# A change to a kernel

A Trainium2 kernel in Tile for eight cores. Each change is traced through the code before it is run; then its result is given, and at the end why.

## The inputs

From the reference program:

~~~python
D_MODEL = 1024
BATCH = 1
SEQ = 1024
DEPTH = 1
CHUNK = 64
Q_BLOCK = 128
PLE_DIM = 256
ROPE_THETA = 10000.0
DA_HEADS = 4
DA_QK_DIM = 64
DA_V_DIM = 128
DA_QK_W = DA_HEADS * 2 * DA_QK_DIM
DA_V_W = DA_HEADS * DA_V_DIM
ML_HEADS = 4
ML_DIM = 128
ML_W = ML_HEADS * ML_DIM
ML_CONV = 4
D_FF = 2816
FF_CONV = 3
EPS = 1e-6
IN_SIZES = (DA_QK_W, DA_QK_W, DA_V_W, 2 * ML_W, ML_W, ML_W, 2 * ML_HEADS, D_MODEL, D_MODEL)
N_IN = DA_QK_W * 2 + DA_V_W + 2 * ML_W + ML_W + ML_W + 2 * ML_HEADS + 2 * D_MODEL
kernel_name = "diffattn_mlstm_gated_hybrid_block"
_first_inputs = setup_float32
_narrow_inputs = setup_float32
~~~

The reference program's inputs, by name, type and shape, before any split over the cores:

~~~text
x: bfloat16 [1, 1024, 1024]
p: bfloat16 [1, 1, 1024, 256]
norm1_g: bfloat16 [1, 1024]
w_in: bfloat16 [1, 1024, 5640]
b_if: bfloat16 [1, 8]
conv_m_w: bfloat16 [1, 4, 1024]
lam_q1: bfloat16 [1, 64]
lam_k1: bfloat16 [1, 64]
lam_q2: bfloat16 [1, 64]
lam_k2: bfloat16 [1, 64]
da_norm_g: bfloat16 [1, 128]
ml_norm_g: bfloat16 [1, 128]
w_ya: bfloat16 [1, 512, 1024]
w_yb: bfloat16 [1, 512, 1024]
w_o: bfloat16 [1, 1024, 1024]
norm2_g: bfloat16 [1, 1024]
w_up: bfloat16 [1, 1024, 5632]
conv_f_w: bfloat16 [1, 3, 2816]
conv_f_b: bfloat16 [1, 2816]
w_down: bfloat16 [1, 2816, 1024]
w_ple: bfloat16 [1, 256, 1024]
w_pg: bfloat16 [1, 1024, 1024]
final_g: bfloat16 [1024]
~~~

## The kernel

This version passes the check below.

~~~python
import math
import numpy as np
import ml_dtypes
from concourse import mybir
import concourse.bass as bass
ACT = mybir.ActivationFunctionType
OP = mybir.AluOpType
AX = mybir.AxisListType
BF = mybir.dt.bfloat16
F32 = mybir.dt.float32
RG = [list(range(8))]
ALL8 = ("core_a", "core_b", "hbm")
EPS = 1e-6
NEG = -1.0e30
def input_shard_spec():
    return {"x": (None, ("core_a", "core_b", "hbm"), None)}
def _bf(a):
    return np.ascontiguousarray(a).astype(ml_dtypes.bfloat16)
def _tables():
    inv = 10000.0 ** (-np.arange(0, 64, 2, dtype=np.float64) / 64)
    ang = np.arange(1024)[None, :] * inv[np.arange(128) % 32][:, None]
    cs = np.concatenate([np.cos(ang), np.sin(ang)], axis=1).astype(np.float32)
    cb = np.zeros((8, 128, 128 + 64 + 128 + 256 + 2))
    for c in range(8):
        j, cb_ = (c + 1) % 2, cb[c]
        cb_[:, 577] = 1.0 if c else 0.0
        for p in range(128):
            if p % 64 < 32:
                cb_[p + 32, p] = -1.0
            else:
                cb_[p - 32, p] = 1.0
        s = np.arange(128)[:, None]
        t = np.arange(64)[None, :]
        cb_[:, 128:192] = np.where(s <= 64 * j + t, 0.0, NEG)
        cb_[0, 192:256] = 1
        cb_[1, 256:320] = 1
        for g in range(2):
            for q in range(4):
                if q > 2 * g + j:
                    cb_[g, 320 + q * 64:320 + (q + 1) * 64] = NEG
    triu = (np.arange(128)[:, None] <= np.arange(128)[None, :])
    cf = np.concatenate([triu, np.eye(128)], axis=1).astype(np.float32)
    return cs, _bf(cb), cf
def kernel(tc, ins, outs):
    nc = tc.nc
    out = outs[0][0]
    V, S, T, G = nc.vector, nc.scalar, nc.tensor, nc.gpsimd
    SY = nc.sync
    pid = nc.partition_id()
    hid = pid // 2
    jid = (pid + 1) % 2
    t_cs, t_cb, t_cf = _tables()
    I32 = mybir.dt.int32
    NE = 4
    def bc(ap, shape, axis):
        return ap.unsqueeze(axis).broadcast_to(shape)
    def exchange(dst, src, repeat=None, rearrange=None, stream=None, behind=None):
        kw = dict(stream=stream) if stream is not None else {}
        with tc.collective(replica_groups=RG, shared_outs=[dst], sems=1, **kw) as cc:
            (r,) = cc.sems
            a = dict(repeat=repeat) if repeat else dict(rearrange=rearrange)
            inc = cc.remote_dma_broadcast_einops(dst, src, remote_sem=r, **a)
            if behind:
                send = next(i for i in reversed(nc.cur_bb.bb.instructions) if "RemoteDMABroadcast" in type(i).__name__ or "Trigger" in type(i).__name__)
                with tc.issue_after(send):
                    behind()
            cc.wait_inc(r, inc, acquire=[dst])
    AG = "R p f -> S p R f"
    A2A = "R p S f -> S p R f"
    with (
        tc.tile_pool(name="cst", bufs=1) as cst,
        tc.tile_pool(name="pw", bufs=1) as pw,
    ):
        ms = tc.manual_schedule(engines={mybir.EngineType.SP})
        ms.__enter__()
        s1m = tc.tile_pool(name="s1", bufs=1)
        s1 = s1m.__enter__()
        pms = []
        def psum(name, bufs):
            m = tc.tile_pool(name=name, bufs=bufs, space=bass.MemoryType.PSUM)
            pms.append(m)
            return m.__enter__()
        wka = s1.tile([128, 8, 128], BF, name="wka")
        wv = s1.tile([128, 8, 264], BF, name="wv")
        W = {"qa": s1.tile([128, 8, 128], BF, name="wqa")}
        cs = s1.tile([128, 2, 1024], F32, name="cs")
        W["km"] = s1.tile([128, 8, 128], BF, name="wkm")
        W["qm"] = s1.tile([128, 8, 128], BF, name="wqm")
        zk = s1.tile([128, 1028], BF, name="zk")
        zq = s1.tile([128, 1028], BF, name="zq")
        dg = s1.tile([128, 8, 128], BF, name="dg")
        for n in ("om", "ga", "gb"):
            W[n] = s1.tile([128, 8, 128], BF, name="w" + n)
        psc = psum("psc", 3)
        pmm = psum("pmm", 2)
        ptr = psum("ptr", 2)
        psm = psum("psm", 1)
        x = ins["x"][0]
        xt = cst.tile([128, 1024], BF, name="xt")
        SY.dma_start(out=xt[:], in_=x)
        ident = cst.tile([128, 128], BF, name="ident")
        SY.dma_start(out=ident[:], in_=nc.inline_tensor(_bf(np.eye(128)), name="c_id")[:])
        g1b = s1.tile([128, 1024], BF, name="g1b")
        SY.dma_start(out=g1b[:], in_=ins["norm1_g"][0].partition_broadcast(128))
        w_in = ins["w_in"][0].rearrange("(k p) n -> p k n", p=128)
        SY.dma_start(out=wka[:], in_=w_in[:, :, bass.ds(hid * 128 + 512, 128)])
        def more(*ns):
            for n in ns:
                c = dict(qa=hid * 128, km=hid * 128 + 2048, qm=hid * 128 + 1536, om=hid * 128 + 3072, ga=pid * 128 + 3592, gb=pid * 128 + 4616)[n]
                SY.dma_start(out=W[n][:], in_=w_in[:, :, bass.ds(c, 128)])
        more("qa")
        SY.dma_start(out=wv[:, :, 256:264], in_=w_in[:, :, 3584:3592])
        cb = cst.tile([128, 578], BF, name="cb")
        SY.dma_start(out=cb[:], in_=nc.inline_tensor(t_cb, name="c_cb")[bass.ds(pid, 1)].rearrange("o p f -> (o p) f"))
        rotm, mmask, indt, dmask = cb[:, 0:128], cb[:, 128:192], cb[0:2, 192:320], cb[0:2, 320:576]
        bif = s1.tile([128, 8], BF, name="bif")
        SY.dma_start(out=bif[:], in_=ins["b_if"][0].partition_broadcast(128))
        lamt = s1.tile([1, 4, 64], BF, name="lamt")
        for n, k in enumerate(("lam_q1", "lam_k1", "lam_q2", "lam_k2")):
            SY.dma_start(out=lamt[:, n, :], in_=ins[k][:, :])
        cf = s1.tile([128, 256], F32, name="cf")
        SY.dma_start(out=cf[:], in_=nc.inline_tensor(t_cf, name="c_cf")[:])
        triut, idf = cf[:, 0:128], cf[:, 128:256]
        cosk, sink = cs[:, 0, :], cs[:, 1, :]
        onesf = cst.tile([128, 128], F32, name="onesf")
        V.memset(onesf[:], 1.0)
        onesbb = cst.tile([128, 128], BF, name="onesbb")
        V.memset(onesbb[:], 1.0)
        RS = 1.0 / 16
        def rsqrt(y, x, n):
            t = cst.tile([128, 132], F32, name="rsq_t", bufs=1) if n > 4 else cst.tile([128, 4], F32, name="rsq_s", bufs=4)
            t = t[:, 0:n]
            V.tensor_scalar(y.bitcast(I32), x.bitcast(I32), -0.5, 1597463007.0, OP.mult, OP.add)
            for c in (-3.0, -12.0):
                if n == 1:
                    V.scalar_tensor_tensor(t, y, x, y, OP.mult, OP.mult)
                else:
                    V.tensor_tensor(t, y, x, OP.mult)
                    V.tensor_tensor(t, t, y, OP.mult)
                V.scalar_tensor_tensor(y, t, c, y, OP.add, OP.mult)
        junk = s1.tile([128, 1024], BF, name="junk", tag="P0", bufs=2)
        ss = s1.tile([128, 1], F32, name="ss1")
        S.activation(ss[:], onesf[:, 0:1], ACT.Square)
        S.activation(junk[:], xt[:], ACT.Square, scale=1.0 / 32, accum_out=ss[:])
        hm = s1.tile([128, 1040], BF, name="hm")
        ptx = psm.tile([128, 512], F32, name="sm")
        for k in range(8):
            T.matmul(ptx[:, 2 * k:2 * k + 2], xt[:, k * 128:(k + 1) * 128], ident[:, 126:128], start=True, stop=True)
        xg = []
        for c in range(2):
            t = s1.tile([128, 512], F32, name="xg", tag="P1", bufs=2)
            V.tensor_tensor(t[:], xt[:, c * 512:(c + 1) * 512], g1b[:, c * 512:(c + 1) * 512], OP.mult)
            xg.append(t)
        V.tensor_scalar(ss[:], ss[:], EPS, 256.0, OP.add, OP.mult)
        rs1 = s1.tile([128, 1], F32, name="rs1")
        rsqrt(rs1[:], ss[:], 1)
        hs = s1.tile([128, 1024], BF, name="hs", tag="Wc", bufs=2)
        pt = ptr.tile([128, 8, 128], BF, name="pt")
        V.tensor_scalar(hs[:, 0:512], xg[0][:], rs1[:], None, OP.mult)
        S.mul(hs[:, 512:1024], xg[1][:], rs1[:])
        for k in range(8):
            T.transpose(pt[:, k, :], hs[:, k * 128:(k + 1) * 128], ident[:])
        V.tensor_copy(hm[:, 0:512], pt[:, 0:4, :].rearrange("p k t -> p (k t)"))
        S.copy(hm[:, 512:1024], pt[:, 4:8, :].rearrange("p k t -> p (k t)"))
        S.copy(hm[:, 1024:1040], ptx[:, 0:16])
        NV = 106
        vrows = s1.tile([NV, 128], BF, name="vrows")
        def small_loads():
            G.dma_start(out=vrows[96:100, :], in_=ins["conv_m_w"][0][:, bass.ds(hid * 128, 128)])
            G.dma_start(out=vrows[100:104, :], in_=ins["conv_m_w"][0][:, bass.ds(hid * 128 + 512, 128)])
            G.dma_start(out=vrows[104:105, :], in_=ins["da_norm_g"][:, :])
            G.dma_start(out=vrows[105:106, :], in_=ins["ml_norm_g"][:, :])
            G.dma_start(out=vrows[0:66, :], in_=ins["conv_f_w"][0].rearrange("t (c p) -> (t c) p", p=128))
            G.dma_start(out=vrows[66:88, :], in_=ins["conv_f_b"][0].rearrange("(c p) -> c p", p=128))
            G.dma_start(out=vrows[88:96, :], in_=ins["norm2_g"][0].rearrange("(c p) -> c p", p=128))
        hTx = s1.tile([128, 8, 1040], BF, name="hT")
        hT = hTx[:, :, 0:1024].rearrange("p r (k t) -> p r k t", t=128)
        exchange(hTx[:], hm[:], repeat=AG, behind=small_loads)
        V.tensor_copy(cs[0:1, 0, 0:1], hm[0:1, 0:1])
        SY.dma_start(out=cs[:].rearrange("p a b -> p (a b)"), in_=nc.inline_tensor(t_cs, name="c_cs")[:])
        SY.dma_start(out=wv[:, :, 0:128], in_=w_in[:, :, bass.ds(hid * 128 + 1024, 128)])
        SY.dma_start(out=wv[:, :, 128:256], in_=w_in[:, :, bass.ds(hid * 128 + 2560, 128)])
        more("km", "qm")
        more("om", "ga", "gb")
        pp = cst.tile([128, 256], BF, name="pp")
        SY.dma_start(out=pp[0:64, :], in_=ins["p"][0, 0][bass.ds(pid * 128 + 64, 64), :])
        SY.dma_start(out=pp[64:128, :], in_=ins["p"][0, 0][bass.ds(pid * 128, 64), :])
        wy = pw.tile([128, 8, 1024], BF, name="wy")
        G.tensor_copy(wy[0:1, 0, 0:1], hTx[0:1, 0, 0:1])
        SY.dma_start(out=wy[:, 0:4, :], in_=ins["w_ya"][0].rearrange("(k p) n -> p k n", p=128))
        SY.dma_start(out=wy[:, 4:8, :], in_=ins["w_yb"][0].rearrange("(k p) n -> p k n", p=128))
        wo = pw.tile([128, 8, 1024], BF, name="wo")
        SY.dma_start(out=wo[:], in_=ins["w_o"][0].rearrange("(k p) n -> p k n", p=128))
        w_up = ins["w_up"][0].rearrange("(k p) n -> p k n", p=128)
        wff = []
        def ffload(pool, g, tag, after=None):
            u = pool.tile([128, 2, 8, 256], BF, name=f"wu{g}", tag=f"wu{tag}")
            if after is not None:
                G.tensor_copy(u[0:1, 0, 0, 0:1], after[0:1, 0, 0:1])
            SY.dma_start(out=u[:, 0], in_=w_up[:, :, g * 256:(g + 1) * 256])
            SY.dma_start(out=u[:, 1], in_=w_up[:, :, 2816 + g * 256:2816 + (g + 1) * 256])
            d = pool.tile([128, 2, 1024], BF, name=f"wd{g}", tag=f"wd{tag}")
            SY.dma_start(out=d[:], in_=ins["w_down"][0][g * 256:(g + 1) * 256, :].rearrange("(k p) n -> p k n", p=128))
            wff.append((u, d))
        for g in range(NE):
            ffload(pw, g, g)
        fgb = cst.tile([128, 1024], BF, name="fgb")
        SY.dma_start(out=fgb[:], in_=ins["final_g"][:].partition_broadcast(128))
        kT = s1.tile([128, 1024], BF, name="kT")
        qT = s1.tile([128, 512], BF, name="qT")
        vA = s1.tile([128, 8, 2, 130], BF, name="vA")
        V.memset(vA[:, :, :, 128:130], 1.0)
        V.memset(zk[:, 0:3], 0.0)
        V.memset(zq[:, 0:3], 0.0)
        def all_tok(k, c):
            return hT[:, 4 * c:4 * c + 4, k, :]
        def own_tok(k):
            return hT[:, :, k, :].rearrange("p b (j i) -> p b j i", j=2)[:, :, bass.ds(jid, 1), :].rearrange("p b j i -> p b (j i)")
        def own_cols(ap):
            return ap.rearrange("p (b j i) -> p b j i", j=2, i=64)[:, :, bass.ds(jid, 1), :].rearrange("p b j i -> p b (j i)")
        def scb():
            return psc.tile([128, 512], F32, name="sc")
        def proj1(w, rhs):
            p = pmm.tile([128, 512], F32, name="mm")
            for k in range(8):
                T.matmul(p[:], w[:, k, :], rhs(k), start=(k == 0), stop=(k == 7))
            return p
        xT = cst.tile([128, 8, 132], BF, name="xT")
        pt = ptr.tile([128, 8, 128], BF, name="pt")
        for k in range(8):
            T.transpose(pt[:, k, :], xt[:, k * 128:(k + 1) * 128], ident[:])
        S.copy(xT[:, :, 0:64], pt[:, :, 64:128])
        S.copy(xT[:, :, 66:130], pt[:, :, 0:64])
        V.tensor_scalar(xT[:, :, 64:66], hTx[:, bass.ds((pid + 7) % 8, 1), 1024:1040].rearrange("p o (k t) -> p (o k) t", t=2), cb[:, 576:578].bitcast(F32), None, OP.mult)
        p = pmm.tile([128, 512], F32, name="mm")
        for _ in range(13):
            T.matmul(p[:], hm[:, 0:128], hm[:, 0:512], start=True, stop=True)
        pks = []
        for c in range(2):
            p = scb()
            for k in range(8):
                T.matmul(p[:], wka[:, k, :], all_tok(k, c), start=(k == 0), stop=(k == 7))
            pks.append(p)
        for c in range(2):
            sl = slice(c * 512, (c + 1) * 512)
            zb = s1.tile([128, 512], BF, name="zb", bufs=2)
            S.copy(zb[:], pks[c][:])
            pr = scb()
            T.matmul(pr[:], rotm, zb[:], start=True, stop=True)
            t1 = s1.tile([128, 512], F32, name="t1", tag="P0", bufs=2)
            t2 = s1.tile([128, 512], F32, name="t2", tag="P1", bufs=2)
            V.tensor_tensor(t1[:], pks[c][:], cosk[:, sl], OP.mult)
            V.tensor_tensor(t2[:], pr[:], sink[:, sl], OP.mult)
            V.tensor_tensor(kT[:, sl], t1[:], t2[:], OP.add)
        pq = proj1(W["qa"], own_tok)
        zb = s1.tile([128, 512], BF, name="zb", bufs=2)
        S.copy(zb[:], pq[:])
        pr = pmm.tile([128, 512], F32, name="mm")
        T.matmul(pr[:], rotm, zb[:], start=True, stop=True)
        t1 = s1.tile([128, 512], F32, name="t1", tag="P0", bufs=2)
        t2 = s1.tile([128, 512], F32, name="t2", tag="P1", bufs=2)
        def by8(ap):
            return ap.rearrange("p (b i) -> p b i", i=64)
        V.tensor_tensor(by8(t1[:]), by8(pq[:]), own_cols(cosk), OP.mult)
        V.tensor_tensor(by8(t2[:]), by8(pr[:]), own_cols(sink), OP.mult)
        V.tensor_tensor(qT[:], t1[:], t2[:], OP.add)
        oD = cst.tile([128, 8, 66], BF, name="oD")
        V.memset(oD[:, 0, 64:66], 0.0)
        oM = cst.tile([128, 8, 66], BF, name="oM")
        V.memset(oM[:, 0, 64:66], 0.0)
        def da_tile(u):
            ext = 256 * (u + 1)
            W = []
            cuts = [(c0, min(ext, c0 + 512)) for c0 in range(0, ext, 512)]
            ls = s1.tile([128, 2, 2], F32, name="ls2", bufs=2)
            for m in range(2):
                qs = qT[64 * m:64 * m + 64, u * 128:(u + 1) * 128]
                mx = s1.tile([128, 2], F32, name="mx", bufs=3)
                ps = []
                for i, (c0, c1) in enumerate(cuts):
                    p = scb()
                    T.matmul(p[:, 0:c1 - c0], qs, kT[64 * m:64 * m + 64, c0:c1], start=True, stop=c1 != ext)
                    if c1 == ext:
                        T.matmul(p[:, c1 - c0 - 256:c1 - c0], indt, dmask, start=False, stop=True)
                    V.tensor_reduce(mx[:, i:i + 1], p[:, 0:c1 - c0], AX.X, OP.max)
                    ps.append(p)
                nm = s1.tile([128, 1], F32, name="nm", bufs=3)
                if len(cuts) == 2:
                    V.tensor_scalar(nm[:], mx[:, 0:1], mx[:, 1:2], -0.125, OP.max, OP.mult)
                else:
                    V.tensor_scalar(nm[:], mx[:, 0:1], -0.125, None, OP.mult)
                P = s1.tile([128, 1024], BF, name=f"P{m}", bufs=2)
                for i, (c0, c1) in enumerate(cuts):
                    S.activation(P[:, c0:c1], ps[i][:, 0:c1 - c0], ACT.Exp, bias=nm[:], scale=0.125, accum_out=ls[:, i, m:m + 1])
                W.append(P)
            return u, ext, W, ls
        def da_mix(u, ext, W, ls):
            rsum = ls[:, 0, :]
            if u >= 2:
                V.tensor_tensor(rsum, rsum, ls[:, 1, :], OP.add)
            r1 = s1.tile([128, 1], F32, name="r1", bufs=2)
            V.reciprocal(r1[:], rsum[:, 1:2])
            V.scalar_tensor_tensor(r1[:], rsum[:, 0:1], nlam[:], r1[:], OP.mult, OP.mult)
            Wc = s1.tile([128, 1024], BF, name="Wc", bufs=2)
            V.scalar_tensor_tensor(Wc[:, 0:ext], W[1][:, 0:ext], r1[:], W[0][:, 0:ext], OP.mult, OP.add)
            return u, ext, Wc, rsum
        def da_out(u, ext, Wc, rsum):
            nk = ext // 128
            pt = ptr.tile([128, 8, 128], BF, name="pt")
            for kb in range(nk):
                T.transpose(pt[:, kb, :], Wc[:, kb * 128:(kb + 1) * 128], ident[:])
            WT = s1.tile([128, 8, 128], BF, name="WT", bufs=2)
            S.copy(WT[:, 0:nk, :], pt[:, 0:nk, :])
            pO = scb()
            for kb in range(nk):
                T.matmul(pO[:, 0:128], WT[:, kb, :], vA[:, kb, 0, 0:128], start=(kb == 0), stop=(kb == nk - 1))
            sq = s1.tile([128, 128], F32, name="sqda")
            ss = s1.tile([128, 1], F32, name="ssda", bufs=2)
            S.activation(sq[:], pO[:, 0:128], ACT.Square, scale=1.0 / math.sqrt(128.0), accum_out=ss[:])
            e2 = s1.tile([128, 1], F32, name="e2", bufs=2)
            V.scalar_tensor_tensor(e2[:], rsum[:, 0:1], EPS, rsum[:, 0:1], OP.mult, OP.mult)
            V.tensor_tensor(ss[:], ss[:], e2[:], OP.add)
            rsqrt(e2[:], ss[:], 1)
            ao = s1.tile([128, 128], BF, name="ao", bufs=2)
            V.tensor_scalar(ao[:], pO[:, 0:128], e2[:], RS, OP.mult, OP.mult)
            pa = ptr.tile([128, 8, 128], BF, name="pt")
            T.transpose(pa[:, 0, :], ao[:], ident[:])
            S.mul(oD[:, 2 * u:2 * u + 2, 0:64], pa[:, 0, :].rearrange("p (s i) -> p s i", s=2), gda[:])
        with tc.high_priority():
            d3 = da_tile(3)
        gl = s1.tile([128, 8, 8], F32, name="gl")
        for t in range(8):
            p = pmm.tile([128, 512], F32, name="mm")
            for k in range(8):
                lastv = T.matmul(p[:, 0:264], hT[:, t, k, :], wv[:, k, :], start=(k == 0), stop=(k == 7))
            S.copy(vA[:, t, :, 0:128], p[:, 0:256].rearrange("p (a e) -> p a e", a=2))
            lastg = V.tensor_tensor(gl[:, t, :], p[:, 256:264], bif[:], OP.add)
        with tc.issue_after(lastv.ins):
            vec = cst.tile([128, NV], F32, name="vec")
            pv = ptr.tile([128, 1024], BF, name="pt")
            T.transpose(pv[:, 0:NV], vrows[:], ident[0:NV, 0:NV])
            V.tensor_copy(vec[:], pv[:, 0:NV])
            gda = cst.tile([128, 1], F32, name="gda")
            V.tensor_scalar(gda[:], vec[:, 104:105], 0.8, None, OP.mult)
            gmlh = cst.tile([128, 1], F32, name="gmlh")
            V.tensor_scalar(gmlh[:], vec[:, 105:106], 0.5, None, OP.mult)
            for t in range(8):
                V.tensor_scalar(dg[:, t, :], ident[:], vec[:, 96 + t:97 + t], None, OP.mult)
            lp = s1.tile([1, 2, 64], F32, name="lp")
            V.tensor_tensor(lp[:, 0, :], lamt[:, 0, :], lamt[:, 1, :], OP.mult)
            V.tensor_tensor(lp[:, 1, :], lamt[:, 2, :], lamt[:, 3, :], OP.mult)
            ls = s1.tile([1, 2], F32, name="ls")
            V.tensor_reduce(ls[:], lp[:], AX.X, OP.add)
            le = s1.tile([1, 2], F32, name="le")
            S.activation(le[:], ls[:], ACT.Exp)
            nl = s1.tile([1, 1], F32, name="nl")
            V.tensor_tensor(nl[:], le[:, 1:2], le[:, 0:1], OP.subtract)
            V.tensor_scalar(nl[:], nl[:], -0.2, None, OP.add)
            pl = psm.tile([128, 512], F32, name="sm")
            T.matmul(pl[:, 0:1], onesf[0:1, :], nl[:], start=True, stop=True)
            nlam = cst.tile([128, 1], F32, name="nlam")
            V.tensor_copy(nlam[:], pl[:, 0:1])
        a_sb = s1.tile([128, 8], F32, name="a_sb")
        Wt = s1.tile([128, 8, 64], BF, name="Wt")
        wkb = s1.tile([128, 8], F32, name="wkb")
        dec = s1.tile([128, 8], F32, name="dec")
        wie = s1.tile([128, 2, 4], F32, name="wie")
        gi = s1.tile([128, 8], F32, name="gi")
        gf = s1.tile([128, 8], F32, name="gf")
        with tc.high_priority():
            V.tensor_copy(gi[:], gl[:, :, bass.ds(hid, 1)].rearrange("p t o -> p (t o)"))
            V.tensor_copy(gf[:], gl[:, :, bass.ds(hid + 4, 1)].rearrange("p t o -> p (t o)"))
            na = s1.tile([128, 8], F32, name="na")
            V.scalar_tensor_tensor(na[:], gf[:], -1.0, gf[:], OP.mult, OP.min)
            ex = s1.tile([128, 8], F32, name="ex")
            S.activation(ex[:], na[:], ACT.Exp)
            sp = s1.tile([128, 8], F32, name="sp")
            S.activation(sp[:], ex[:], ACT.Ln, bias=1.0)
            lf = s1.tile([128, 8], F32, name="lf")
            V.scalar_tensor_tensor(lf[:], gf[:], 0.0, sp[:], OP.min, OP.subtract)
            LP = s1.tile([128, 9], F32, name="LP")
            V.memset(LP[:, 0:1], 0.0)
            V.tensor_tensor_scan(LP[:, 1:9], onesf[:, 0:8], lf[:], 0.0, OP.mult, OP.add)
            pb = psm.tile([128, 512], F32, name="sm")
            T.matmul(pb[:, 0:8], triut, lf[:], start=True, stop=False)
            T.matmul(pb[:, 0:8], onesf[:], LP[:, 0:8], start=False, stop=True)
            V.tensor_tensor(a_sb[:], gi[:], pb[:, 0:8], OP.subtract)
            Bs = s1.tile([128, 8], F32, name="Bs")
            V.tensor_copy(Bs[:], pb[:, 0:8])
            pr = psm.tile([128, 512], F32, name="sm")
            T.matmul(pr[0:8, 0:128], a_sb[:], idf, start=True, stop=True)
            T.matmul(pr[0:8, 128:256], Bs[:], idf, start=True, stop=True)
            ab8 = s1.tile([8, 256], F32, name="ab8")
            V.tensor_copy(ab8[:], pr[0:8, 0:256])
            m8 = s1.tile([8, 128], F32, name="m8")
            V.tensor_tensor_scan(m8[:], ab8[:, 0:128], ab8[:, 0:128], 0.0, OP.max, OP.max)
            pr = psm.tile([128, 512], F32, name="sm")
            T.matmul(pr[0:1, 0:8], m8[:, 127:128], idf[0:8, 0:8], start=True, stop=True)
            mc = s1.tile([1, 9], F32, name="mc")
            V.memset(mc[:, 0:1], 0.0)
            V.tensor_tensor_scan(mc[:, 1:9], onesf[0:1, 0:8], pr[0:1, 0:8], 0.0, OP.mult, OP.max)
            pr = psm.tile([128, 512], F32, name="sm")
            T.matmul(pr[0:8, 0:1], mc[:, 0:8], onesf[0:1, 0:1], start=True, stop=True)
            T.matmul(pr[:, 8:17], onesf[0:1, :], mc[:], start=True, stop=True)
            mcb = s1.tile([128, 17], F32, name="mcb")
            V.tensor_copy(mcb[0:8, 9:10], pr[0:8, 0:1])
            V.tensor_copy(mcb[:, 0:9], pr[:, 8:17])
            dk = s1.tile([128, 2, 8], F32, name="dk")
            V.tensor_tensor(dk[:, 0], mcb[:, 0:8], mcb[:, 1:9], OP.subtract)
            V.tensor_tensor(dk[:, 1], a_sb[:], mcb[:, 1:9], OP.subtract)
            S.activation(dec[:], dk[:, 0], ACT.Exp)
            S.activation(wkb[:], dk[:, 1], ACT.Exp)
            mown = s1.tile([8, 64], F32, name="mown")
            V.tensor_scalar(mown[:], m8[:, bass.ds(jid * 64, 64)], mcb[0:8, 9:10], None, OP.max)
            mdi = s1.tile([8, 8, 64], F32, name="mdi")
            V.tensor_tensor(mdi[:], bc(mown[:], [8, 8, 64], 1), bc(idf[0:8, 0:8], [8, 8, 64], 2), OP.mult)
            pM = psm.tile([128, 512], F32, name="sm")
            T.matmul(pM[:], onesf[0:8, :], mdi[:].rearrange("o b i -> o (b i)"), start=True, stop=True)
            wa = s1.tile([128, 4, 132], F32, name="wa", tag="hh")
            wa = wa[:].rearrange("p a b -> p (a b)")[:, 0:512].rearrange("p (b i) -> p b i", i=64)
            V.tensor_tensor(wa, bc(a_sb[:], [128, 8, 64], 2), by8(pM[:]), OP.subtract)
            G.tensor_tensor(wa, wa, bc(mmask, [128, 8, 64], 1), OP.add)
            S.activation(Wt[:], wa, ACT.Exp)
            u = s1.tile([8, 2, 64], F32, name="u8")
            V.tensor_scalar(u[:, 0], mown[:], mcb[0:8, 9:10], -1.0, OP.subtract, OP.mult)
            V.scalar_tensor_tensor(u[:, 1], mown[:], -1.0, ab8[:, bass.ds(jid * 64 + 128, 64)], OP.mult, OP.subtract)
            V.tensor_scalar(u[:, 1], u[:, 1], math.log(4.0 * math.sqrt(128.0)), 40.0, OP.add, OP.min)
            S.activation(u[:], u[:], ACT.Exp)
            pr = psm.tile([128, 512], F32, name="sm")
            for bb in range(2):
                for q in range(2):
                    T.matmul(pr[64 * bb:64 * bb + 64, 4 * q:4 * q + 4], u[:, q, :], idf[0:8, bb:8:2], start=True, stop=True)
            V.tensor_copy(wie[:].rearrange("p a b -> p (a b)"), pr[:, 0:8])
        for z, n in ((zk, "km"), (zq, "qm")):
            for c in range(2):
                p = proj1(W[n], lambda k: all_tok(k, c))
                S.copy(z[:, 3 + c * 512:515 + c * 512], p[:])
        kc = s1.tile([128, 1024], BF, name="kc", tag="g1b")
        qc = s1.tile([128, 8, 64], BF, name="qc")
        for c in range(2):
            p = pmm.tile([128, 512], F32, name="mm")
            for t in range(4):
                T.matmul(p[:], dg[:, 4 + t, :], zk[:, c * 512 + t:c * 512 + t + 512], start=(t == 0), stop=(t == 3))
            tk = s1.tile([128, 512], BF, name="tk", bufs=2)
            S.activation(tk[:], p[:], ACT.Tanh, scale=0.5)
            V.scalar_tensor_tensor(kc[:, c * 512:(c + 1) * 512], tk[:], 1.0, p[:], OP.add, OP.mult)
        p = pmm.tile([128, 512], F32, name="mm")
        for t in range(4):
            T.matmul(p[:], dg[:, t, :], own_cols(zq[:, t:t + 1024]), start=(t == 0), stop=(t == 3))
        tk = s1.tile([128, 512], BF, name="tk", bufs=2)
        S.activation(tk[:], p[:], ACT.Tanh, scale=0.5)
        V.scalar_tensor_tensor(qc[:].rearrange("p b i -> p (b i)"), tk[:], 1.0, p[:], OP.add, OP.mult)
        po = proj1(W["om"], own_tok)
        to = s1.tile([128, 512], BF, name="tk", bufs=2)
        S.activation(to[:], po[:], ACT.Tanh, scale=0.5)
        so = s1.tile([128, 512], BF, name="so")
        V.tensor_scalar(so[:], to[:], 1.0, gmlh[:], OP.add, OP.mult)
        KW = s1.tile([128, 1040], BF, name="KW", tag="hm")[:, 0:1024].rearrange("p (b t) -> p b t", t=128)
        SW = s1.tile([128, 8, 64], BF, name="SW")
        hh = s1.tile([128, 4, 132], F32, name="hh")
        def ml_head():
            pKT = ptr.tile([128, 8, 128], BF, name="pt")
            for b in range(8):
                T.transpose(pKT[:, b, :], kc[:, b * 128:(b + 1) * 128], ident[:])
            V.tensor_tensor(KW, pKT[:], bc(wkb[:], [128, 8, 128], 2), OP.mult)
            pS = psm.tile([128, 512], F32, name="sm")
            for b in range(8):
                T.matmul(pS[:, b * 64:(b + 1) * 64], kc[:, b * 128:(b + 1) * 128], qc[:, b, :], start=True, stop=True)
            V.tensor_tensor(SW[:], by8(pS[:]), Wt[:], OP.mult)
        Cb = s1.tile([128, 8, 130], BF, name="Cb")
        V.memset(Cb[:, 0, :], 0.0)
        def ml_state():
            prev = None
            for b0 in range(0, 7, 3):
                pc = scb()
                for b in range(b0, min(7, b0 + 3)):
                    o = (b - b0) * 129
                    T.matmul(pc[:, o:o + 129], KW[:, b, :], vA[:, b, 1, 0:129], start=True, stop=True)
                    C = s1.tile([128, 129], F32, name="C", bufs=3)
                    if prev is None:
                        V.tensor_copy(C[:], pc[:, o:o + 129])
                    else:
                        V.scalar_tensor_tensor(C[:], prev[:], dec[:, b:b + 1], pc[:, o:o + 129], OP.mult, OP.add)
                    S.copy(Cb[:, b + 1, 0:129], C[:])
                    prev = C
        def ml_pair(pr):
            pi = scb()
            for bb in range(2):
                b = 2 * pr + bb
                T.matmul(pi[64 * bb:64 * bb + 64, 0:129], SW[:, b, :], vA[:, b, 1, 0:129], start=True, stop=True)
                T.matmul(pi[64 * bb:64 * bb + 64, 129:258], qc[:, b, :], Cb[:, b, 0:129], start=True, stop=True)
            et = s1.tile([128, 129], F32, name="et", bufs=2)
            S.mul(et[:], pi[:, 129:258], wie[:, 0, pr:pr + 1])
            V.tensor_tensor(hh[:, pr, 0:129], et[:], pi[:, 0:129], OP.add)
        def ml_tail():
            D = s1.tile([128, 4], F32, name="D")
            den = hh[:, :, 128]
            V.scalar_tensor_tensor(D[:], den, -1.0, den, OP.mult, OP.max)
            V.tensor_tensor(D[:], D[:], wie[:, 1, :], OP.max)
            D2 = s1.tile([128, 4], F32, name="D2")
            V.scalar_tensor_tensor(D2[:], D[:], EPS, D[:], OP.mult, OP.mult)
            mv = s1.tile([128, 4, 2], F32, name="mv")
            for pr in range(4):
                st = s1.tile([128, 6], F32, name="st", bufs=2)
                V.bn_stats(st[:], hh[:, pr, 0:128])
                V.bn_aggr(mv[:, pr, :], st[:])
            V.tensor_tensor(D2[:], mv[:, :, 1], D2[:], OP.add)
            V.tensor_scalar(D2[:], D2[:], 256.0, None, OP.mult)
            rsqrt(D[:], D2[:], 4)
            ph = ptr.tile([128, 8, 128], BF, name="pt")
            for pr in range(4):
                hmn = s1.tile([128, 128], BF, name="hmn", bufs=2)
                V.tensor_scalar(hmn[:], hh[:, pr, 0:128], mv[:, pr, 0:1], D[:, pr:pr + 1], OP.subtract, OP.mult)
                T.transpose(ph[:, pr, :], hmn[:], ident[:])
            V.tensor_tensor(oM[:, :, 0:64], ph[:, 0:4, :].rearrange("p a (s i) -> p (a s) i", s=2), by8(so[:]), OP.mult)
            V.tensor_copy(oM[:, 1:8, 64:66], oM[:, 0:7, 62:64])
        gst = cst.tile([128, 8, 2, 130], BF, name="gst")
        gs = [gst[:, :, n, :] for n in range(2)]
        def merge_gate(n, w, c):
            p = proj1(w, lambda k: all_tok(k, c))
            d = gs[n][:, 4 * c:4 * c + 4, :]
            v = p[:].rearrange("p (b j i) -> p b j i", j=2, i=64)
            S.activation(d[:, :, 0:64], v[:, :, 1, :], ACT.Tanh, scale=0.5)
            S.activation(d[:, :, 66:130], v[:, :, 0, :], ACT.Tanh, scale=0.5)
        rD = cst.tile([128, 8, 66], BF, name="rD")
        rM = cst.tile([128, 8, 66], BF, name="rM")
        rgt = cst.tile([128, 8, 2, 130], BF, name="rgt")
        rg = [rgt[:, :, n, :] for n in range(2)]
        with tc.high_priority():
            m3 = da_mix(*d3)
            d2 = da_tile(2)
            da_out(*m3)
            ml_head()
            m2 = da_mix(*d2)
            d1 = da_tile(1)
            da_out(*m2)
            ml_state()
            ml_pair(0)
            ml_pair(1)
            m1 = da_mix(*d1)
            d0 = da_tile(0)
            da_out(*m1)
            ml_pair(2)
            ml_pair(3)
            m0 = da_mix(*d0)
            da_out(*m0)
            ml_tail()
            V.tensor_copy(oD[:, 1:8, 64:66], oD[:, 0:7, 62:64])
        for n in range(2):
            for c in range(2):
                merge_gate(n, W["ga" if n == 0 else "gb"], c)
            V.memset(gs[n][:, 0, 64:66], 0.0)
            V.tensor_copy(gs[n][:, 1:8, 64:66], gs[n][:, 0:7, 62:64])
        exchange(rM[:], oM[:], rearrange=A2A, stream="m")
        exchange(rD[:], oD[:], rearrange=A2A, stream="d")
        exchange(rgt[:].rearrange("p r n f -> p r (n f)"), gst[:].rearrange("p s n f -> p s (n f)"), rearrange=A2A, stream="g")
        for m in reversed(pms):
            m.__exit__(None, None, None)
        s1m.__exit__(None, None, None)
        with (
            tc.tile_pool(name="late", bufs=1, reuse_waits="tile") as late,
            tc.tile_pool(name="pb", bufs=6, space=bass.MemoryType.PSUM) as pb,
            tc.tile_pool(name="pd", bufs=2, space=bass.MemoryType.PSUM) as pd,
        ):
            NL = 9
            for g in range(NE, NL):
                ffload(late, g, g, rgt[:, :, 0, :] if g == NE + 2 else None)
            wple = late.tile([128, 2, 1024], BF, name="wple")
            SY.dma_start(out=wple[:], in_=ins["w_ple"][0].rearrange("(k p) n -> p k n", p=128))
            def bank():
                return pb.tile([128, 512], F32, name="b")
            def dbank():
                return pd.tile([128, 512], F32, name="d")
            def w130(t):
                return t[:, 0:390].rearrange("p (d t) -> p d t", t=130)
            dsl = [(0, 3), (3, 6), (6, 8)]
            ys = []
            for w0, r in ((0, rD), (4, rM)):
                rv = r[:].rearrange("p (h j) f -> p h (j f)", j=2)
                bs = []
                for lo, hi in dsl:
                    b = bank()
                    for d in range(lo, hi):
                        for h in range(4):
                            T.matmul(b[:, (d - lo) * 130:(d - lo + 1) * 130], wy[:, w0 + h, d * 128:(d + 1) * 128], rv[:, h, 0:130], start=(h == 0), stop=(h == 3))
                    bs.append(b)
                ys.append(bs)
            pT = cst.tile([128, 2, 128], BF, name="pT")
            ph = pd.tile([128, 1024], BF, name="d")
            for k in range(2):
                T.transpose(ph[:, k * 128:(k + 1) * 128], pp[:, k * 128:(k + 1) * 128], ident[:])
            S.copy(pT[:].rearrange("p k t -> p (k t)"), ph[:, 0:256])
            mg = late.tile([128, 8, 130], BF, name="mg")
            for i, (lo, hi) in enumerate(dsl):
                m1 = late.tile([128, 3, 130], BF, name="m1", bufs=2)
                m2 = late.tile([128, 3, 130], BF, name="m2", bufs=2)
                n = hi - lo
                V.scalar_tensor_tensor(m1[:, 0:n], rg[0][:, lo:hi, :], 1.0, w130(ys[0][i])[:, 0:n], OP.add, OP.mult)
                V.scalar_tensor_tensor(m2[:, 0:n], rg[1][:, lo:hi, :], 1.0, w130(ys[1][i])[:, 0:n], OP.add, OP.mult)
                V.tensor_tensor(mg[:, lo:hi, :], m1[:, 0:n], m2[:, 0:n], OP.add)
            wpg = pw.tile([128, 8, 1024], BF, name="wpg", tag="wy")
            SY.dma_start(out=wpg[:], in_=ins["w_pg"][0].rearrange("(k p) n -> p k n", p=128))
            ob = [dbank(), dbank(), bank()]
            for d in range(8):
                for k in range(8):
                    T.matmul(ob[d // 3][:, (d % 3) * 130:(d % 3) * 130 + 130], wo[:, k, d * 128:(d + 1) * 128], mg[:, k, :], start=(k == 0), stop=(k == 7))
            x1 = late.tile([128, 8, 132], F32, name="x1")
            x1b = late.tile([128, 8, 132], BF, name="x1b")
            sqs = late.tile([128, 8, 130], BF, name="sqs")
            for i, (lo, hi) in enumerate(dsl):
                n = hi - lo
                V.scalar_tensor_tensor(x1[:, lo:hi, 0:130], w130(ob[i])[:, 0:n], 0.5, xT[:, lo:hi, 0:130], OP.mult, OP.add)
                V.tensor_tensor(x1b[:, lo:hi, 0:130], x1[:, lo:hi, 0:130], bc(vec[:, 88 + lo:88 + hi], [128, n, 130], 2), OP.mult)
                S.activation(sqs[:, lo:hi, :], x1[:, lo:hi, 0:130], ACT.Square, scale=1.0 / 32)
            pss = bank()
            for k in range(8):
                T.matmul(pss[:, 0:130], onesbb[:], sqs[:, k, :], start=(k == 0), stop=(k == 7))
            rsb = late.tile([128, 132], F32, name="rsb")
            se = late.tile([128, 130], F32, name="se")
            V.tensor_scalar(se[:], pss[:, 0:130], EPS, 256.0, OP.add, OP.mult)
            rsqrt(rsb[:, 0:130], se[:], 130)
            def two(ap):
                return ap.rearrange("p (s i) -> p s i", i=66)[:, :, 0:64]
            rs2 = late.tile([128, 128], BF, name="rs2")
            V.tensor_copy(rs2[:].rearrange("p (s i) -> p s i", s=2), two(rsb[:]))
            dn = [dbank(), dbank()]
            def up(g):
                wu, wd = wff[g]
                pa = bank()
                pg_ = bank()
                for t in range(2):
                    for k in range(8):
                        T.matmul(pa[:, t * 130:(t + 1) * 130], wu[:, 0, k, t * 128:(t + 1) * 128], x1b[:, k, 0:130], start=(k == 0), stop=(k == 7))
                for t in range(2):
                    for k in range(8):
                        T.matmul(pg_[:, t * 128:(t + 1) * 128], wu[:, 1, k, t * 128:(t + 1) * 128], two(x1b[:, k, :]), start=(k == 0), stop=(k == 7))
                ab = late.tile([128, 2, 132], BF, name="ab", bufs=3)
                V.tensor_tensor(ab[:, :, 2:132], pa[:, 0:260].rearrange("p (t n) -> p t n", t=2), bc(rsb[:, 0:130], [128, 2, 130], 1), OP.mult)
                V.tensor_copy(ab[:, :, 0:2], ab[:, :, 130:132])
                cv = late.tile([128, 2, 2, 64], BF, name="cv", bufs=3)
                for t in range(2):
                    f = 2 * g + t
                    av = ab[:, t, :].rearrange("p (s i) -> p s i", s=2)
                    V.tensor_scalar(cv[:, t], av[:, :, 0:64], vec[:, f:f + 1], vec[:, 66 + f:67 + f], OP.mult, OP.add)
                    V.scalar_tensor_tensor(cv[:, t], av[:, :, 1:65], vec[:, 22 + f:23 + f], cv[:, t], OP.mult, OP.add)
                    V.scalar_tensor_tensor(cv[:, t], av[:, :, 2:66], vec[:, 44 + f:45 + f], cv[:, t], OP.mult, OP.add)
                ge = late.tile([128, 2, 128], BF, name="ge", bufs=3)
                S.activation(ge[:].rearrange("p t n -> p (t n)"), cv[:].rearrange("p t s i -> p (t s i)"), ACT.Gelu_apprx_tanh)
                gr = late.tile([128, 2, 128], F32, name="gr", bufs=3)
                V.tensor_tensor(gr[:], pg_[:, 0:256].rearrange("p (t n) -> p t n", t=2), bc(rs2[:], [128, 2, 128], 1), OP.mult)
                ff = late.tile([128, 2, 128], BF, name="ff", bufs=3)
                G.tensor_tensor(ff[:], ge[:], gr[:], OP.mult)
                return g, wd, ff
            def down(g, wd, ff):
                for t in range(2):
                    for d in range(8):
                        T.matmul(dn[d // 4][:, (d % 4) * 128:(d % 4 + 1) * 128], wd[:, t, d * 128:(d + 1) * 128], ff[:, t, :], start=(g == 0 and t == 0 and d % 4 == 0), stop=(g == 10 and t == 1 and d % 4 == 3))
            pend = []
            for g in range(11):
                pend.append(up(g))
                if len(pend) > 2:
                    down(*pend.pop(0))
                    if len(wff) < 11:
                        ffload(pw if g - 2 < NE else late, len(wff), g - 2)
            pl_ = [bank(), bank()]
            for d in range(8):
                for k in range(2):
                    T.matmul(pl_[d // 4][:, (d % 4) * 128:(d % 4 + 1) * 128], wple[:, k, d * 128:(d + 1) * 128], pT[:, k, :], start=(k == 0), stop=(k == 1))
            for a in pend:
                down(*a)
            x2 = late.tile([128, 8, 128], F32, name="x2")
            x2b = late.tile([128, 8, 128], BF, name="x2b")
            x1v = x1[:].rearrange("p d (s i) -> p d s i", s=2)[:, :, :, 0:64]
            for c in range(2):
                dsl_ = slice(4 * c, 4 * c + 4)
                V.tensor_tensor(x2[:, dsl_].rearrange("p d (s i) -> p d s i", s=2), dn[c][:].rearrange("p (d s i) -> p d s i", d=4, s=2), x1v[:, dsl_], OP.add)
                S.copy(x2b[:, dsl_], x2[:, dsl_])
            x3b = late.tile([128, 8, 130], BF, name="x3b", tag="mg")[:, :, 0:128]
            sq3 = late.tile([128, 8, 130], BF, name="sq3", tag="sqs")[:, :, 0:128]
            ptf = pb.tile([128, 1024], BF, name="b")
            pgs = [bank(), bank()]
            for c in range(2):
                for d in range(4 * c, 4 * c + 4):
                    for k in range(8):
                        T.matmul(pgs[c][:, (d % 4) * 128:(d % 4 + 1) * 128], wpg[:, k, d * 128:(d + 1) * 128], x2b[:, k, :], start=(k == 0), stop=(k == 7))
            pss = bank()
            for c in range(2):
                dsl_ = slice(4 * c, 4 * c + 4)
                tp = late.tile([128, 512], BF, name="tp", bufs=2)
                S.activation(tp[:], pgs[c][:], ACT.Tanh, scale=0.5)
                u3 = late.tile([128, 512], F32, name="u3", bufs=1)
                V.scalar_tensor_tensor(u3[:], tp[:], 1.0, pl_[c][:], OP.add, OP.mult)
                V.scalar_tensor_tensor(x3b[:, dsl_], u3[:].rearrange("p (d t) -> p d t", d=4), 0.5, x2[:, dsl_], OP.mult, OP.add)
                S.activation(sq3[:, dsl_], x3b[:, dsl_], ACT.Square, scale=1.0 / 32)
                for d in range(4 * c, 4 * c + 4):
                    T.transpose(ptf[:, d * 128:(d + 1) * 128], x3b[:, d, :], ident[:])
                for d in range(4 * c, 4 * c + 4):
                    T.matmul(pss[:, 0:1], sq3[:, d, :], onesbb[:, 0:1], start=(d == 0), stop=(d == 7))
            sf = late.tile([128, 1], F32, name="sf")
            V.tensor_scalar(sf[:], pss[:, 0:1], EPS, 256.0, OP.add, OP.mult)
            rf = late.tile([128, 1], F32, name="rf")
            rsqrt(rf[:], sf[:], 1)
            r6 = pw.tile([128, 8, 1024], BF, name="r6", tag="wo")
            for c in range(2):
                o = late.tile([128, 512], BF, name="o", bufs=2)
                V.scalar_tensor_tensor(o[:], ptf[:, c * 512:(c + 1) * 512], rf[:], fgb[:, c * 512:(c + 1) * 512], OP.mult, OP.mult)
                exchange(r6[:, :, c * 512:(c + 1) * 512], o[:], repeat=AG)
                ov = out.rearrange("(r s i) d -> i s r d", s=2, i=64)
                for s in range(2):
                    (SY if s else S).dma_start(out=ov[:, 1 - s, :, c * 512:(c + 1) * 512], in_=r6[64 * s:64 * s + 64, :, c * 512:(c + 1) * 512])
        ms.__exit__(None, None, None)
~~~

## The check

Each version is built for the chip and then run in the instruction-level simulator with its race detector on. The run must end, and the outputs must be finite and agree with the reference within bounds. A version can fail by a data race, a semaphore race, a deadlock, NaN or inf, wrong values, a read of memory that it has not written, or a refusal by the build. The simulator fills memory that was never written with NaN and refuses most reads of bytes that still belong to an earlier tile. Tile gives a tile its slot at its first write; tiles of one tag take their slots in the order in which the code first writes them, while other ready work may be reordered; a deadlock over slots is found when the kernel is built.

## Change 1, to the kernel above

~~~diff
--- before.py
+++ after.py
@@ -141,23 +141,20 @@
         junk = s1.tile([128, 1024], BF, name="junk", tag="P0", bufs=2)
         ss = s1.tile([128, 1], F32, name="ss1")
         S.activation(ss[:], onesf[:, 0:1], ACT.Square)
-        S.activation(junk[:], xt[:], ACT.Square, scale=1.0 / 32, accum_out=ss[:])
+        sb = s1.tile([128, 1], F32, name="sb1")
+        S.activation(junk[:, 0:512], xt[:, 0:512], ACT.Square, scale=0.5, accum_out=ss[:])
+        V.tensor_tensor_reduce(out=junk[:, 512:1024], in0=xt[:, 512:1024], in1=xt[:, 512:1024], scale=0.25, scalar=256 * EPS, op0=OP.mult, op1=OP.add, accum_out=sb[:])
         hm = s1.tile([128, 1040], BF, name="hm")
         ptx = psm.tile([128, 512], F32, name="sm")
         for k in range(8):
             T.matmul(ptx[:, 2 * k:2 * k + 2], xt[:, k * 128:(k + 1) * 128], ident[:, 126:128], start=True, stop=True)
-        xg = []
-        for c in range(2):
-            t = s1.tile([128, 512], F32, name="xg", tag="P1", bufs=2)
-            V.tensor_tensor(t[:], xt[:, c * 512:(c + 1) * 512], g1b[:, c * 512:(c + 1) * 512], OP.mult)
-            xg.append(t)
-        V.tensor_scalar(ss[:], ss[:], EPS, 256.0, OP.add, OP.mult)
+        V.tensor_tensor(ss[:], ss[:], sb[:], OP.add)
         rs1 = s1.tile([128, 1], F32, name="rs1")
         rsqrt(rs1[:], ss[:], 1)
         hs = s1.tile([128, 1024], BF, name="hs", tag="Wc", bufs=2)
         pt = ptr.tile([128, 8, 128], BF, name="pt")
-        V.tensor_scalar(hs[:, 0:512], xg[0][:], rs1[:], None, OP.mult)
-        S.mul(hs[:, 512:1024], xg[1][:], rs1[:])
+        for sl, e in ((slice(640, 1024), G), (slice(0, 256), V), (slice(256, 640), V)):
+            e.scalar_tensor_tensor(hs[:, sl], xt[:, sl], rs1[:], g1b[:, sl], OP.mult, OP.mult)
         for k in range(8):
             T.transpose(pt[:, k, :], hs[:, k * 128:(k + 1) * 128], ident[:])
         V.tensor_copy(hm[:, 0:512], pt[:, 0:4, :].rearrange("p k t -> p (k t)"))
~~~

### Trace

1. The diff by hunk.
   - Statistic: the `S.activation(junk[:], xt[:], ...)` over 1024 columns becomes a ScalarE half on `junk[:, 0:512]` with `accum_out=ss[:]`, plus a VectorE `tensor_tensor_reduce` on columns 512:1024 with `accum_out=sb[:]`. The new tile is `sb1`, [128, 1] F32 in `s1`.
   - The two `xg` tiles (tag `P1`, two slots) and their two multiplies go.
   - `V.tensor_scalar(ss[:], ss[:], EPS, 256.0, OP.add, OP.mult)` becomes `V.tensor_tensor(ss[:], ss[:], sb[:], OP.add)`.
   - `hs` is now written by three `scalar_tensor_tensor` instructions: GpSimd on 640:1024, VectorE on 0:256 and 256:640.
   - No PSUM bank and no explicit semaphore is named in the hunk.

2. Does the scaling still agree? The old value was (Σx²/1024 + EPS)·256 = Σx²/4 + 256·EPS. The new ScalarE half gives Σ(0.5x)² = Σx²/4 over columns 0 to 511. The VectorE half multiplies `xt` by `xt`, scales by 0.25 and adds from a start of `256 * EPS`, which gives Σx²/4 + 256·EPS over columns 512 to 1023. The sum `ss + sb` equals the old value, with the epsilon counted once. This takes `scale` as the product's multiplier and `scalar` as the start of the sum, which is the reading under which the two constants fit. `rsqrt(rs1[:], ss[:], 1)` then gets the same input as before. Its result is 1/sqrt(256·(mean+EPS)) times the iteration's own gain: each pass multiplies by (y²x − 3), then (y²x − 12). Neither line changed, so the factor is the one that the rest of the kernel expects.

3. Does the warm-up value in `ss` leak in? `S.activation(ss[:], onesf[:, 0:1], ACT.Square)` leaves 1.0, and the next activation's accumulator output goes to the same bytes. If that output added to the old contents, the previous version would have normalised by mean + 1 rather than mean. The old formula had no term to remove the 1, so the accumulator output replaces it. Both writers are on ScalarE and name `ss`, a tracked tile. `sb` needs no initial value in memory, because its start is the immediate `scalar`; its first access is the accumulator write, and the read follows in `V.tensor_tensor`.

4. Is the read of `ss` and `sb` ordered? `sb` is produced and consumed on VectorE. The Trainium skill's VectorE page warns that the drain does not make a same-engine read-after-write safe and that a semaphore is needed. `sb[:]` and `ss[:]` are declared operands, `accum_out` included, and Tile generates the waits from tile accesses. `ss` crosses from ScalarE to VectorE by the same tracking. The in-place `ss + sb` reads and writes one element per partition, so no shifted overlap arises. These accesses are ordered.

5. Can the two writers of `junk` collide? ScalarE writes columns 0:512 and VectorE writes 512:1024 of one bf16 slot. The ranges are disjoint, bytes 0 to 1023 and 1024 to 2047. `junk` is never read. Its slot in tag `P0` is later taken by `t1`, whose first write must wait for the release, which depends on both accessors. Nothing waits back on `t1`, so no cycle closes there.

6. What does removing `xg` do to tag `P1`? The tag's order was xg, xg, t2, t2, t2, then the `P1` tiles of `da_tile`. It now starts at t2. Each of these is 2048 bytes: 512 F32 or 1024 BF16. The slot size and `bufs=2` stay. The first two t2 tiles take free slots, and the third waits for the first t2's reader, `V.tensor_tensor(kT[:, sl], t1[:], t2[:], OP.add)`, which precedes it in code. No deadlock is introduced.

7. Space: `sb1` adds one padded 32-byte slot, while tag `P1` stays. Large items: `pw` 81,920 bytes; `cst` about 23,200; `s1` weights, tables and activations about 81,280; smaller `s1` tiles about 21,056. The total is about 207,456 before and 207,488 after, against about 208 KiB. More than 5 KiB remains.

8. Is `hs` covered fully? The slices are 0:256, 256:640 and 640:1024, widths 256 + 384 + 384 = 1024. Transposes k = 0, 1 read the first slice, k = 2, 3, 4 the second (640 = 5·128), k = 5, 6, 7 the GpSimd slice. The first trip reads 0:128, a middle trip k = 4 reads 512:640, and the last reads 896:1024. No block straddles two writers. TensorE waits on tracked writes from GpSimd as from VectorE.

9. Values of `hs`: (xt·rs1)·g1b replaces (xt·g1b)·rs1. The VectorE page gives fp32 inside, so the difference is an fp32 rounding ahead of one bf16 rounding. `g1b` was read only by the removed multiplies and is now read here after its `SY.dma_start`. Its slot passes to `kc` (tag `g1b`), whose write must now wait for the GpSimd reader too. That reader depends only on `xt`, `rs1` and `g1b`, far upstream of `kc`.

10. Is each operand legal for its engine? GpSimd gets `hs`, `xt`, `rs1` and `g1b`, all SBUF, so the rule against PSUM on GpSimd holds. Starts are partition 0, so the quadrant rule for two SBUF inputs is met on VectorE as well. Column starts 256, 512 and 640 in bf16 are element aligned. `rs1` is a [128, 1] pointer scalar. `sb` is F32, so accumulation does not land in a narrow dtype, though the elementwise output `junk` is bf16, as it already was for the ScalarE accumulation.

11. Do `G.scalar_tensor_tensor` and `V.tensor_tensor_reduce` exist for the build? The first is new on GpSimd here, where the code used `tensor_tensor` and `tensor_copy`; the second is new altogether. The Trainium skill does not say that either is refused, nor does it expressly allow them. This question stays open; it is the only route to a refusal that was found.

12. GpSimd neighbours: the new instruction comes before `small_loads` and the `wy` copy. The loads are traced under `issue_after(send)`, the send depends on `hm`, and `hm` depends on `hs`. The chain runs from the new instruction to the send to the loads, with no backward edge. The cross-core warning about consecutive Pool instructions concerns reads of another core's partitions; this operation is per partition, and `rs1` comes from VectorE. Sharing the SBUF port with VectorE only delays one side.

13. Weighing: arithmetic, coverage, slots and ordering all close. The riskiest new access is the GpSimd write of `hs[:, 640:1024]`. Its ordering closes at `T.transpose(pt[:, k, :], hs[:, k * 128:(k + 1) * 128], ident[:])`, a tracked read of whole slices. A build refusal of one of the two new instruction forms remains possible but is not shown. The forecast is a pass, with that reservation.

Verdict before the run: it passes the check (chance of passing: 57 in 100).

### Result

The version was refused by the build.

~~~text
ValueError: I-186: Engine Pool is invalid for TensorScalarPtr instruction. Must be DVE. A scalar_tensor_tensor runs only on the Vector engine (DVE), and the compiler refuses the program. Use nc.vector.scalar_tensor_tensor
~~~

## Trying a fix

The message I-186 names Engine Pool, the instruction TensorScalarPtr and the builder scalar_tensor_tensor, and asks for DVE. The change's loop over `sl, e` pairs `slice(640, 1024)` with `G`, so its first pass calls `G.scalar_tensor_tensor` on `hs[:, 640:1024]`. The other two pairs use `V`. Step 11 left the legality of this form open. It is the only scalar_tensor_tensor issued on `G`; the remaining GpSimd compute uses `tensor_tensor` and `tensor_copy`, so no other line needs mending. The repair can supply an engine that may run the fused multiply. Naming `V` in that pair keeps the three slices, the single bf16 rounding and the removal of `xg`. Two `G.tensor_tensor` products would also avoid the form, but need an intermediate tile or a second rounding.

~~~diff
--- before.py
+++ after.py
@@ -154,5 +154,5 @@
         hs = s1.tile([128, 1024], BF, name="hs", tag="Wc", bufs=2)
         pt = ptr.tile([128, 8, 128], BF, name="pt")
-        for sl, e in ((slice(640, 1024), G), (slice(0, 256), V), (slice(256, 640), V)):
+        for sl, e in ((slice(640, 1024), V), (slice(0, 256), V), (slice(256, 640), V)):
             e.scalar_tensor_tensor(hs[:, sl], xt[:, sl], rs1[:], g1b[:, sl], OP.mult, OP.mult)
         for k in range(8):
~~~

All three fused multiplies now run on the engine that the message asks for. They still cover 256 + 384 + 384 = 1024 columns, with no new tile and no added bytes, and the tracked transposes wait for them. The remaining risk is `V.tensor_tensor_reduce`: a refusal that the first one hid, or a meaning of `scale` and `scalar` other than the one its constants assume. That risk is moderate; a pass is likelier. Chance of passing: 83 in 100.

The patched version passed the check.

The run confirms that the fused multiply builds on `V` and that the three slices pass with `V.tensor_tensor_reduce` left in place; the patched version was not run on a chip. The patch cures the fault for the check. It gives up GpSimd's share of `hs`, columns 640 to 1023. The split statistic and the removal of `xg` stay.

## Why change 1 failed

The rule that decides comes from the build's message: a `scalar_tensor_tensor` runs only on the Vector engine, whatever its shapes, slots and order of events. Before the change `hs` was safe because the same product was made of forms that their engines take: `V.tensor_tensor` into `xg`, then `V.tensor_scalar` for one half and `S.mul` for the other. GpSimd had no part in it.

On a chip. The build refuses this version, so no program exists and nothing reaches a chip.

The trace in hindsight. Step 11 named the right question, whether `G.scalar_tensor_tensor` exists for the build, but left it open, and step 13 then forecast a pass. Step 10 tested memory, partitions and alignment, but not whether the engine takes the instruction form. The printed code gave a hint: every `scalar_tensor_tensor` in the passing kernel is on `V`.

The other doubt of step 11, `V.tensor_tensor_reduce`, is settled for the build and the simulator by the patched version, which keeps it. The run also supports step 2's reading of `scale`, since the outputs agree within bounds. It says less about `scalar`: 256·EPS is small beside a usual Σx²/4, so a pass hardly tests it. Step 9 holds that only an fp32 rounding differs, which agrees with the old F32 `xg`. In step 7 the large total remains an estimate and decides nothing.

To carry over. When a change moves an instruction to another engine, check the instruction form against the engine as well as its operands: `scalar_tensor_tensor` is accepted only on the Vector engine, while this kernel's plain `tensor_tensor` add and multiply on SBUF operands build on GpSimd.
